# A change to a kernel

A Trainium2 kernel in raw Bass. Each change is traced through the code before it is run; then its result is given, and at the end why.

## The inputs

From the reference program:

~~~python
D_MODEL = 1024
BATCH = 1
SEQ = 256
DEPTH = 1
D_FF = 2816
F_GROUPS = 4
F_GROUP_CH = 128
F_WIDTH = F_GROUPS * F_GROUP_CH
DA_HEADS = 4
DA_HEAD_DIM = 64
DA_V_DIM = 2 * DA_HEAD_DIM
QK_WIDTH = DA_HEADS * 2 * DA_HEAD_DIM
V_WIDTH = DA_HEADS * DA_V_DIM
GATE_WIDTH = 2 * D_MODEL
IN_WIDTH = F_WIDTH + 2 * QK_WIDTH + V_WIDTH + GATE_WIDTH
REL_BUCKETS = 32
REL_MAX_DIST = 128
Q_BLOCK = 128
NORM_EPS = 1e-6
SUBLN_EPS = 1e-5
DEPTH_2 = 2
CHUNK = 64
N_A_LAYERS = DEPTH_2 // 2
N_B_LAYERS = DEPTH_2 - N_A_LAYERS
A_WIDTH = 2 * D_MODEL
A_GROUP_LEN = 128
A_HEAD_CH = 128
A_HEADS = A_WIDTH // A_HEAD_CH
B_HEAD_DIM = 64
B_HEADS = D_MODEL // B_HEAD_DIM
B_WIDTH = B_HEADS * B_HEAD_DIM
B_PREV_CHUNKS = 8
B_BAND = (B_PREV_CHUNKS + 1) * CHUNK
B_LEFT_PAD = B_PREV_CHUNKS * CHUNK
REL_CLIP = 256
N_REL = 2 * REL_CLIP + 1
EPS = 1e-6
NEG_INF = -1e30
_drawn_inputs = setup_inputs
def setup_inputs(seed=0):
    out = dict(first_inputs(seed))
    for name, value in second_inputs(seed + 1).items():
        if name != "x":
            out[name + "_2"] = value
    return out
def setup_inputs(seed=0):
    import zlib
    import numpy as np
    out = dict(_drawn_inputs(seed))
    spreads = {}
    factors = {'ffn1_norm': 4.879,
     'mix_norm': 2.947,
     'lambda_k1': 8.0,
     'lambda_q2': 8.0,
     'subln_g': 7.006,
     'ffn2_norm': 6.946,
     'a_norm_g_2': 3.753,
     'a_ln_g_2': 8.0,
     'a_ln_b_2': 8.0,
     'kv_norm_g_2': 8.0,
     'b_norm_g_2': 8.0,
     'final_norm_g_2': 2.843}
    for name, (base, spread) in spreads.items():
        noise = np.random.default_rng([zlib.crc32(name.encode()), seed]).standard_normal(out[name].shape)
        drawn = base * np.exp(spread * noise) if base else spread * noise
        out[name] = __import__('jax').numpy.asarray(drawn.astype(out[name].dtype))
    for name, factor in factors.items():
        out[name] = (out[name] * factor).astype(out[name].dtype)
    return out
~~~

## The kernel

This version passes the check below. Parts that the changes do not touch are left out, as marked.

~~~python
from contextlib import ExitStack
import numpy as np
import concourse.bass as bass
from concourse import mybir
from concourse.alu_op_type import AluOpType as ALU
P = 128
TOK = 256
NT = TOK // P
D = 1024
KD = D // P
BC = 256
FF = 2816
NF = FF // BC
HEADS1, VDIM1, DH = 4, 128, 64
HEADS2 = 16
AW = 2048
CHUNK = 64
# ... lines 18 to 21 left out
BUCKETS = list(range(15, -1, -1)) + list(range(17, 32))
STEPS = [1 - n for n in N_FROM[::-1]] + N_FROM
NSTEP = len(STEPS)
# ... lines 25 to 43 left out
NTH = {b: n for n, b in enumerate(BLOCKS)}
NB = len(BLOCKS)
NRAW, NHL = 4, 4
LEAD = 3
LANDED, _of_slot = [], [0] * NRAW
for _n, _b in enumerate(BLOCKS):
    _of_slot[_n % NRAW] += 32 if _b[1] == "yab" else 16
# ... lines 51 to 61 stand in the diff
GAINS = ["ffn1_norm", "mix_norm", "ffn2_norm", "final_norm", "a_norm_g_2", "kv_norm_g_2", "b_norm_g_2",
         "final_norm_g_2"]
def rows_done(g, t, half=1):
    return 2 * UNITS.index((g, t)) + half + 1
def squares_done(g, t):
    return 2 * [u for u in UNITS if u[0] != 6].index((g, t)) + 2
SEMS = {
# ... lines 69 to 72 left out
    "ident": "identity (2 steps)", "half": "the exponent -1/2",
    "acc_end": "banks of ACC that TensorE has ended (3 a phase; the last one counts in used)",
    "res": "half rows of X that took ACC", "ssq": "half rows squared", "var": "variances for GpSimd",
# ... lines 76 to 82 stand in the diff
    "bias_dve": "VectorE's sums (3 heads a step)", "bias_acc": "GpSimd's additions for head 3",
    "bias_out": "heads 0 and 1 -> SBUF",
    "lam": "VectorE's steps of lambda", "lam_act": "exponentials of lambda",
    "m_q": "Q -> SBUF", "m_k": "K -> SBUF", "m_v": "V -> SBUF", "m_uf": "Fourier input -> SBUF",
    "m_s": "score banks", "m_add": "bias added", "m_max": "row maxima", "m_neg": "negated maxima",
    "m_exp": "exponentials", "m_rcp": "1 / row sums", "m_c2": "lambda / row sum", "m_t2": "second softmax scaled",
    "m_attn": "attention rows", "m_pT_ps": "attention transposed", "m_pT": "and in SBUF", "m_pv": "attention * V",
    "m_on": "o -> SBUF", "m_sq": "o squared", "m_ssq": "sums of o squared", "m_onn": "o normalised (4 a step)",
# ... lines 91 to 100 stand in the diff
    "b_pT_ps": "probabilities transposed (3)", "b_pTa": "banks G, U of them in SBUF (2)", "b_pTb": "bank R",
    "b_pv": "probabilities * V", "b_oz": "o / row sum (2)", "b_sz": "silu(z)", "b_ozz": "o * silu(z)",
    "b_ozT": "and transposed",
}
def build(nc, T, out):
    f32, f32r, i32 = mybir.dt.float32, mybir.dt.float32r, mybir.dt.int32
    ACT, AX = mybir.ActivationFunctionType, mybir.AxisListType
    ctx = ExitStack()
    with ctx:
        KB = 1024
        cursor = [-(-nc.sbuf_base // 64) * 64]
        def at(name, cols, dt, offset):
            return nc.alloc_sbuf_tensor_at(name, [P, cols], dt, offset=offset)
# ... lines 114 to 122 left out
        X = sb("residual", NT * D)
        XN = sb("xn", NT * D)
        xn1 = cursor[0] - 4 * D
        HH_LAST, HL_LAST = at("h_hi_last", 512, f32r, xn1), at("h_lo_last", 512, f32r, xn1 + 2 * KB)
        XT = [sb("xT_hi", KD * TOK, f32r), sb("xT_lo", KD * TOK, f32r)]
        GAIN = [sb("gain0", D), sb("gain1", D)]
        SA, SB, H = sb("stage_a", 512), sb("stage_b", 512), sb("h", 512)
        HH, HL = sb("h_hi", 512, f32r), sb("h_lo", 512, f32r)
        OSQ = at("o_squared", 512, f32, cursor[0] - 2 * KB)
        IDENT = sb("ident", P)
        ST = sb("stats", 112)
        HALF = sb("minus_half", 4)
        r0 = region(16 * KB)
        XK = [at("xTk_hi", KD * TOK, f32r, r0), at("xTk_lo", KD * TOK, f32r, r0 + 8 * KB)]
        FT = [at("fourierT_hi", 4 * TOK, f32r, r0), at("fourierT_lo", 4 * TOK, f32r, r0 + 4 * KB)]
        OT = [at("attnT_hi", 4 * TOK, f32r, r0 + 8 * KB), at("attnT_lo", 4 * TOK, f32r, r0 + 12 * KB)]
        VG = at("v_gelu", NT * AW, f32, r0)
        a0 = region(44 * KB)
# ... lines 141 to 152 left out
        SGN = [at(f"bias_sign{b}", 512, f32, r0 + b * 2 * KB) for b in range(4)]
        BASE = at("bias_base", HEADS1, f32, a0 + 43 * KB + 512)
# ... lines 155 to 172 stand in the diff
            return ap.rearrange("p (a c) -> p a c", a=a)
        def fbc(ap, n):
# ... lines 175 to 204 left out
        def hi(act, n):
            if n < NB:
                act.wait_ge(full[n % NRAW], LANDED[n])
                if n >= NHL:
                    act.wait_ge(S["used"], n - NHL + 1)
                act.activation(HI[n % NHL][:, :], RAW[n % NRAW][:, :], ACT.Copy).then_inc(S["hi"], 1)
        def lo(dve, n):
            if n < NB:
                dve.wait_ge(S["hi"], n + 1)
                dve.tensor_tensor(LO[n % NHL][:, :], RAW[n % NRAW][:, :], HI[n % NHL][:, :].bitcast(f32),
                                  ALU.subtract).then_inc(S["lo"], 1)
        def lo_half(dve, n, half):
            if half == 0:
                dve.wait_ge(S["hi"], n + 1)
            c = slice(half * KD * BC // 2, (half + 1) * KD * BC // 2)
            op = dve.tensor_tensor(LO[n % NHL][:, c], RAW[n % NRAW][:, c], HI[n % NHL][:, c].bitcast(f32), ALU.subtract)
            if half:
                op.then_inc(S["lo"], 1)
# ... lines 223 to 228 left out
        def to_features(pe, n, bank, x, k0=0, nk=KD, half_way=0):
# ... lines 230 to 241 left out
        def to_tokens(pe, n, bank, x, tiles=range(NT), half_way=0, ks=range(KD)):
# ... lines 243 to 257 left out
        def contract_part(pe, ph, i, t, halves=(0, 1)):
# ... lines 259 to 275 left out
        def contract_last(pe, ph, q=None):
# ... lines 277 to 289 left out
        def transposes(pe, q, t):
            g = q if q < 3 else q + 1
            for half in range(2):
                b = 2 * t + half
                pe.wait_ge(S["xn"], rows_done(g, t, half))
                for k in range(4):
                    c = t * D + (4 * half + k) * P
                    end = pe.transpose(xt_bank(q, b)[:, k * P:(k + 1) * P], XN[:, c:c + P], IDENT[:, :])
                end.then_inc(S["xt_ps"], 1)
        def pe_ffn(pe, ph, q, after=None):
# ... lines 300 to 433 left out
        def pe_gates(pe):
# ... lines 435 to 469 left out
            for i in range(2, 4):
# ... lines 471 to 473 left out
                if i == 2:
# ... lines 475 to 524 stand in the diff
            for bank, heads in ((G, (0, 2)), (U, (1, 3))):
# ... lines 526 to 530 left out
                end.then_inc(S["b_s"], 1)
            pe.wait_ge(S["hl"], H0["chunk"] + i)
# ... lines 533 to 562 left out
        def b_ozT(pe, i):
            pe.wait_ge(S["b_ozz"], i + 1)
            for r in range(2):
                for qt in range(NT):
                    end = pe.transpose(R[:, r * TOK + qt * P:r * TOK + (qt + 1) * P],
# ... lines 568 to 574 stand in the diff
                if i == 0:
                    pe.wait_ge(S["xt_lo"], 16 + 1)
                    to_tokens(pe, n, M, XK, (0,), half_way=16 + 2)
                    transposes(pe, 4, 1)
                    pe.wait_ge(S["xt_lo"], 16 + 3)
                    to_tokens(pe, n, M, XK, (1,), half_way=16 + 4).then_inc(S["used"], 1)
# ... lines 581 to 622 left out
        def half_row(t, c):
            return slice(t * D + c * 512, t * D + (c + 1) * 512)
        def square(act, g, t, c):
            act.activation(SA[:, :] if (t, c) == (1, 0) else XN[:, half_row(t, c)], X[:, half_row(t, c)], ACT.Square,
                           scale=D ** -0.5,
                           accum_out=ST[:, 4 * g + 2 * t + c:4 * g + 2 * t + c + 1]).then_inc(S["ssq"], 1)
        def variance(dve, g, t):
            dve.wait_ge(S["ssq"], squares_done(g, t))
            c = RS_COL["norm", g, t][0]
            k = 4 * g + 2 * t
            dve.tensor_scalar(ST[:, c:c + 1], ST[:, k:k + 1], ST[:, k + 1:k + 2], 1e-6, ALU.add,
                              ALU.add).then_inc(S["var"], 1)
# ... lines 635 to 637 left out
            pool.tensor_tensor(ST[:, c:c + w], ST[:, c:c + w], HALF[:, 0:w], ALU.pow).then_inc(S["rsqrt"], 1)
        def rows(dve, g, t, dst, rstd_of=None):
            what = ("norm", g if rstd_of is None else rstd_of, t)
            c = RS_COL[what][0]
            dve.wait_ge(S["rsqrt"], RS_ORDER.index(what) + 1)
            dve.wait_ge(S[f"gain{g % 2}"], 16 * (g // 2 + 1))
            for n in range(2):
                dve.scalar_tensor_tensor(out=dst[:, half_row(t, n)], in0=X[:, half_row(t, n)], scalar=ST[:, c:c + 1],
                                         in1=GAIN[g % 2][:, n * 512:(n + 1) * 512], op0=ALU.mult,
                                         op1=ALU.mult).then_inc(S["xn"], 1)
        def add_acc(dve, t, c, scale):
            dve.scalar_tensor_tensor(out=X[:, half_row(t, c)], in0=ACC[2 * t + c][:, :], scalar=scale,
                                     in1=X[:, half_row(t, c)], op0=ALU.mult, op1=ALU.add).then_inc(S["res"], 1)
# ... lines 651 to 653 left out
        def xt_hi(act, q, x, b):
            act.wait_ge(S["xt_ps"], 4 * q + b + 1)
            act.activation(xt_dst(x[0], b), v3(xt_bank(q, b)[:, :], 4), ACT.Copy).then_inc(S["xt_hi"], 1)
        def xt_lo(dve, q, x, b):
# ... lines 658 to 660 left out
        def h_hi(act, ph, i):
            if 0 < i < COUNT[ph] - 1:
                act.wait_ge(S["used"], NTH[ph, CONTRACT[ph], i - 1] + 1)
            if (ph, i) == ("ffn2", 0):
                act.wait_ge(S["hT"], 1)
                act.activation(HH[:, :], M[:, :], ACT.Copy).then_inc(S["hh"], 1)
                return
            act.wait_ge(S["h"], H0[ph] + i + 1)
            act.activation(h_parts(ph, i)[0][:, :], H[:, :], ACT.Copy).then_inc(S["hh"], 1)
        def act_norm(act, r, g, q=None, x=None):
            for t, c in ((0, 0), (0, 1), (1, 0), (1, 1)):
                if q is not None and (t, c) == (1, 0):
                    xt_hi(act, q, x, 0)
                act.wait_ge(S["res"], 4 * r + 2 * t + c + 1)
                square(act, g, t, c)
            if q is not None:
                for b in range(1, 4):
                    xt_hi(act, q, x, b)
        def act_turn(act, r, g, q, x, n):
            hi(act, n + 1)
            for t in range(NT):
                for c in range(2):
                    act.wait_ge(S["res"], 4 * r + 2 * t + c + 1)
                    square(act, g, t, c)
                hi(act, n + 2 + t)
                xt_hi(act, q, x, 2 * t)
                xt_hi(act, q, x, 2 * t + 1)
        def act_ffn(act, ph):
            for i in range(NF):
                n = NTH[ph, "gate", i]
                bias = ph == "ffn1"
# ... lines 692 to 708 left out
                if 0 < i < NF - 1:
                    h_hi(act, ph, i)
                    hi(act, n + 2 + LEAD)
# ... lines 712 to 719 stand in the diff
                act.wait_ge(S["m_neg"], 2 * j + b // 2 + 1)
                for s in range(2):
                    o = XN[:, b * 512 + s * TOK:b * 512 + (s + 1) * TOK]
                    act.activation(o, o, ACT.Exp, bias=ST[:, 80 + 2 * b + s:81 + 2 * b + s],
                                   accum_out=ST[:, 88 + 2 * b + s:89 + 2 * b + s]).then_inc(S["m_exp"], 1)
        def t1_act(act, n):
            act.wait_ge(S["m_t1_ps"], n)
            act.activation(SA[:, :], M[:, :], ACT.Copy).then_inc(S["m_t1a"], 1)
# ... lines 728 to 757 left out
        def act_mixin(act):
# ... lines 759 to 776 left out
            m_pT_act(act, 0)
# ... lines 778 to 783 stand in the diff
            n = NTH["gates", "ga", 0]
            def gate_a(i):
                act.wait_ge(S["used"], NTH["gates", "ga", i] + 1)
                act.wait_ge(S["h"], H0["gates"] + i)
                act.activation(SA[:, :], G[:, :], ACT.Sigmoid).then_inc(S["silu"], 1)
# ... lines 789 to 818 left out
            hi(act, n + 15)
# ... lines 820 to 869 stand in the diff
            act.wait_ge(S["b_pT_ps"], 3 * i + 2)
            act.activation(PTB[:, 512:1024], U[:, :], ACT.Copy).then_inc(S["b_pTa"], 1)
        def h_hi_chunk(act, i):
            act.wait_ge(S["b_ozT"], i + 1)
            if 0 < i < 3:
                act.wait_ge(S["used"], NTH["chunk", "bout", i - 1] + 1)
            act.activation(h_parts("chunk", i)[0][:, :], R[:, :], ACT.Copy).then_inc(S["hh"], 1)
        def act_chunk(act):
            for i in range(4):
                n = NTH["chunk", "v", i]
                act.wait_ge(S["used"], n + 1)
# ... lines 881 to 887 stand in the diff
                else:
                    act.wait_ge(S["h"], H0["chunk"])
                act.activation(SB[:, :], G[:, :], ACT.Copy).then_inc(S["b_k"], 1)
                hi(act, n + 1 + LEAD)
                act.wait_ge(S["used"], n + 3)
                act.activation(GAIN[0][:, 0:512], U[:, :], ACT.Copy, scale=DH ** -0.5).then_inc(S["b_q"], 1)
                if i:
                    h_hi_chunk(act, i - 1)
                for c in range(8):
# ... lines 897 to 900 left out
                    act.activation(o, o, ACT.Exp, bias=ST[:, 80 + c:81 + c],
                                   accum_out=ST[:, 88 + c:89 + c]).then_inc(S["b_exp"], 1)
# ... lines 903 to 915 left out
        def h_lo(dve, ph, i):
            dve.wait_ge(S["hh"], H0[ph] + i + 1)
            a, b = h_parts(ph, i)
            src = M if (ph, i) == ("ffn2", 0) else H
            dve.tensor_tensor(b[:, :], src[:, :], a[:, :].bitcast(f32), ALU.subtract).then_inc(S["hl"], 1)
        def dve_turn(dve, r, g, q, ph, scale, x, n):
# ... lines 922 to 941 left out
        def dve_residual(dve, r, g, ph, scale, dst):
# ... lines 943 to 953 left out
        def dve_norm1(dve, q, g, x):
            xt_lo(dve, q, x, 0)
            variance(dve, g, 1)
            xt_lo(dve, q, x, 1)
            rows(dve, g, 1, XN)
            xt_lo(dve, q, x, 2)
            xt_lo(dve, q, x, 3)
# ... lines 961 to 1023 left out
        def bias_out(act):
            act.wait_ge(S["bias_dve"], 3 * NSTEP)
            for h, bank in enumerate((M, R)):
                act.activation(B1_OF[:, :, h, :], v3(bank[:, :], NT), ACT.Copy).then_inc(S["bias_out"], 1)
# ... lines 1028 to 1139 left out
            dve.tensor_scalar(r, r, 1.0 / VDIM1, 1e-5, ALU.mult, ALU.add).then_inc(S["var"], 1)
# ... lines 1141 to 1166 left out
        def dve_gates(dve):
            n = NTH["gates", "ga", 0]
            def gated(i):
                dve.wait_ge(S["yab_f"], i + 1)
                dve.wait_ge(S["silu"], H0["gates"] + i + 1)
                dve.tensor_tensor(SA[:, :], M[:, :], SA[:, :], ALU.mult).then_inc(S["gated_f"], 1)
                dve.wait_ge(S["used"], NTH["gates", "yab", i] + 1)
                dve.wait_ge(S["act_b"], i + 1)
                dve.tensor_tensor(SB[:, :], R[:, :], SB[:, :], ALU.mult).then_inc(S["gated_o"], 1)
                dve.wait_ge(S["gated_f"], i + 1)
                dve.wait_ge(S["gated_o"], i + 1)
                dve.wait_ge(S["hl"], H0["gates"] + i)
                dve.tensor_tensor(H[:, :], SA[:, :], SB[:, :], ALU.add).then_inc(S["h"], 1)
# ... lines 1180 to 1199 left out
            for c in range(14, 17):
                lo(dve, n + c)
# ... lines 1202 to 1268 stand in the diff
            hb = HB[:, i * 4 * TOK:(i + 1) * 4 * TOK].rearrange("p (h k) -> p h k", h=4)
            for n, bank in enumerate((G, U)):
                dve.wait_ge(S["b_s"], 4 * i + n + 1)
                dve.tensor_tensor(v3(XN[:, 0:D], 4)[:, n::2, ::-1], v3(bank[:, :], 2)[:, :, ::-1], hb[:, n::2, :],
                                  ALU.add).then_inc(S["b_add"], 1)
            dve.wait_ge(S["b_add"], 3 * i + 2)
            dve.tensor_reduce(ST[:, 80:84], v3(XN[:, 0:D], 4), AX.X, ALU.max).then_inc(S["b_max"], 1)
# ... lines 1276 to 1284 left out
        def b_oz_dve(dve, i):
# ... lines 1286 to 1292 left out
            dve.tensor_tensor(H[:, :], H[:, :], SA[:, :], ALU.mult).then_inc(S["b_ozz"], 1)
        def b_hl_dve(dve, i):
            dve.wait_ge(S["hh"], H0["chunk"] + i + 1)
            a, b = h_parts("chunk", i)
            dve.tensor_tensor(b[:, :], R[:, :], a[:, :].bitcast(f32), ALU.subtract).then_inc(S["hl"], 1)
        def b_pT_dve(dve, i):
            dve.wait_ge(S["b_pT_ps"], 3 * i + 3)
# ... lines 1300 to 1319 stand in the diff
                else:
                    dve.wait_ge(S["b_hb"], 16)
                    dve.memset(v3(HB[:, :], HEADS2)[0:CHUNK, :, 0:CHUNK], NEG).then_inc(S["b_mask"], 1)
# ... lines 1323 to 1325 left out
                dve.reciprocal(ST[:, 88:96], ST[:, 88:96]).then_inc(S["b_rcp"], 1)
# ... lines 1327 to 1336 left out
        def pool_bias(pool):
            for s in range(1, NSTEP):
                pool.wait_ge(S["bias_prod"], s + 1)
                pool.wait_ge(S["lo"], AFTER_LO[s])
                if s > 1:
# ... lines 1342 to 1348 stand in the diff
        block = ctx.enter_context(nc.Block())
        @block.sync
        def _(sp):
            for t in range(NT):
                sp.dma_start(X[:, t * D:(t + 1) * D], T["x"][0, t * P:(t + 1) * P, :]).then_inc(S[f"x_in{t}"], 16)
# ... lines 1354 to 1357 left out
            for m, name in enumerate(("lambda_q1", "lambda_k1", "lambda_q2", "lambda_k2")):
                sp.dma_start(LQ[:, m * DH:(m + 1) * DH], T[name][0].partition_broadcast(P)).then_inc(S["const_in"], 16)
            sp.dma_start(SUBG[:, :], T["subln_g"][0].partition_broadcast(P)).then_inc(S["const_in"], 16)
            sp.dma_start(CC[:, :], T["dft_ch"]).then_inc(S["const_in"], 16)
            sp.dma_start(CS[:, :].rearrange("p (t c k) -> p t c k", t=NT, c=2), T["dft_tok"]).then_inc(S["const_in"], 16)
            for n in range(LEAD, NB):
                b = BLOCKS[n - LEAD]
                if b == ("gates", "ga", 0):
# ... lines 1366 to 1372 stand in the diff
                    load_gain(sp, 6)
                load_block(sp, n)
            load_gain(sp, 7)
            rows_out = out[0].rearrange("(t p) (n c) -> t n p c", p=P, n=2)
            for t in range(NT):
                for n in range(2):
                    sp.wait_ge(S["xn"], rows_done(7, t, n))
# ... lines 1380 to 1382 left out
        def _(pool):
            pool.memset(IDENT[:, :], 0.0).then_inc(S["ident"], 1)
            pool.memset(HALF[:, :], -0.5).then_inc(S["half"], 1)
            pool.wait_ge(S["ident"], 1)
            pool.affine_select(out=IDENT[:, :], in_=IDENT[:, :], compare_op=ALU.not_equal, fill=1.0, base=0,
                               pattern=[[-1, P]], channel_multiplier=1).then_inc(S["ident"], 1)
            pool.wait_ge(S["half"], 1)
# ... lines 1390 to 1414 stand in the diff
            src = bass.AP(T["b_rel_bias_2"].tensor, P + 1, [[1, P], [NREL2, HEADS2], [1, TOK]])
            pool.dma_start(v3(HB[:, :], HEADS2), src).then_inc(S["b_hb"], 16)
# ... lines 1417 to 1419 left out
        def _(act):
# ... lines 1421 to 1440 left out
            act_turn(act, 0, 1, 1, XT, NTH["mixin", "v", 0])
            act_mixin(act)
# ... lines 1443 to 1452 stand in the diff
            act_norm(act, 4, 7)
        @block.vector
        def _(dve):
# ... lines 1456 to 1466 left out
            dve_ffn(dve, "ffn1")
# ... lines 1468 to 1473 stand in the diff
            variance(dve, 7, 1)
            rows(dve, 7, 1, XN)
        @block.tensor
        def _(pe):
            pe.wait_ge(S["ident"], 2)
# ... lines 1479 to 1485 stand in the diff
    import concourse.bacc as bacc
# ... lines 1487 to 1495 left out
    parts = [arrays.pop(name).reshape(AW // BC, BC) for name in ("a_ln_g_2", "a_ln_b_2", "a_b_s_2")]
    arrays["a_par"] = np.concatenate(parts, axis=1)
    nc = bacc.Bacc("TRN2", target_bir_lowering=False, num_devices=1)
    T = {name: nc.dram_tensor("in_" + name, a.shape, mybir.dt.from_np(a.dtype), kind="ExternalInput").ap()
# ... lines 1500 to 1504 left out
~~~

## The check

Each version is built for the chip and then run in the instruction-level simulator with its race detector on. The run must end, and the outputs must be finite and agree with the reference within bounds. A version can fail by a data race, a semaphore race, a deadlock, NaN or inf, wrong values, a read of memory that it has not written, or a refusal by the build. The simulator fills memory that was never written with NaN and refuses most reads of bytes that still belong to an earlier tile. The race detector takes semaphore waits and drains, with what follows from them, as order. Queue order serves between TensorE's matmuls and transposes, except in the row-tile case below; on another engine it does not order a compute instruction's write after an earlier compute instruction's read, whatever the distance. It also counts as data races, when nothing orders them, two engines on one PSUM bank and 32-partition quadrant, reads included; two matmuls from different row tiles of one tiling mode into one bank and quadrant; and two Pool instructions in which different Q7 cores both read or both write the same 16 partitions, the cores being counted from each operand's start partition. A wait on an engine's compute instruction covers its earlier compute instructions. Most reads of SBUF or PSUM bytes last written under another tensor's name are refused, padding included.

## Change 1, to the kernel above

~~~diff
--- before.py
+++ after.py
@@ -51,11 +51,11 @@
     LANDED.append(_of_slot[_n % NRAW])
 H0 = {"ffn1": 0, "gates": 11, "ffn2": 15, "gmlp": 26, "chunk": 34}
 ACT_B0 = {"gates": 0, "gmlp": 4}
-UNITS = [(0, 0), (0, 1), (1, 0), (1, 1), (2, 0), (2, 1), (3, 0), (4, 0), (3, 1), (4, 1),
+UNITS = [(0, 0), (0, 1), (1, 0), (1, 1), (2, 0), (2, 1), (4, 0), (4, 1), (3, 0), (3, 1),
          (5, 0), (5, 1), (6, 0), (6, 1), (7, 0), (7, 1)]
 RS_COL = {("norm", g, t): (32 + 2 * g + t, 1) for g in (0, 1) for t in range(NT)}
 RS_COL |= {("head", 0): (74, 4), ("head", 1): (74, 4)}
-RS_COL |= {("norm", g, t): (32 + 2 * g + t, 1) for g, t in UNITS if g in (2, 3, 4)}
+RS_COL |= {("norm", 2, t): (36 + t, 1) for t in range(NT)} | {("pair", t): (38 + 2 * t, 2) for t in range(NT)}
 RS_COL |= {("ln",): (72, 2)}
 RS_COL |= {("norm", g, t): (32 + 2 * g + t, 1) for g in (5, 7) for t in range(NT)}
 RS_ORDER = list(RS_COL)
@@ -76,7 +76,7 @@
     "rsqrt": "powers by GpSimd", "xn": "half rows normalised", "xt_ps": "banks of transposed rows",
     "xt_hi": "their hi parts", "xt_lo": "their lo parts", "out_done": "output stored",
     "silu": "first gate (bank G) -> SA", "act_b": "second gate (bank U) -> SB", "h": "h in SBUF",
-    "hh": "hi part of h", "hl": "lo part of h", "hT": "h of token-major blocks transposed",
+    "warm": "tables loaded ahead", "hh": "hi part of h", "hl": "lo part of h", "hT": "h of token-major blocks transposed",
     "yab_f": "Fourier half of a yab block multiplied", "gated_f": "Fourier branch gated", "gated_o": "attention branch gated",
     "bias_pos": "positions, bucket table and steps loaded", "bias_rel": "steps of bias_prepare",
     "bias_sign": "ScalarE's signs of key - query - step", "bias_prod": "its products of them with head 3's rises",
@@ -91,10 +91,12 @@
     "m_oT": "o transposed", "m_oT_hi": "its hi part", "m_oT_lo": "its lo part",
     "m_t1_ps": "channel DFT", "m_t1a": "token tile 0 of it in SBUF", "m_t1b": "token tile 1",
     "m_ft_ps": "token DFT", "m_ft_hi": "its hi part", "m_ft_lo": "its lo part",
-    "a_v": "v after gelu", "a_mu": "steps of its mean", "a_sq": "sums of (v - mean)^2", "a_zero": "W_s^T masked part",
+    "a_xg": "half rows of X times the final norm's gain", "a_pair": "steps of the two norms' variances",
+    "a_v": "v after gelu", "a_bn": "its statistics by 256", "a_mv": "its mean and variance (a token tile each)",
+    "a_mu": "its negated mean", "a_zero": "W_s^T masked part",
     "a_par": "LayerNorm parameters loaded", "a_ws": "W_s loaded", "a_wt_ps": "W_s transposed",
-    "a_wt": "and in SBUF (2 parts)", "a_vn": "v normalised (2 tiles)", "a_vg": "times gain", "a_vs": "plus bias",
-    "a_mix": "tokens mixed", "a_zu": "b_s added (2 tiles)", "a_mx": "times silu(z)",
+    "a_wt": "and in SBUF (2 parts)", "a_vg": "(v - mean) * gain (2 tiles)", "a_vs": "v after LayerNorm (2 tiles)",
+    "a_mix": "tokens mixed", "a_zu": "b_s added", "a_ss": "gelu(u) * silu(z)",
     "b_hb": "relative bias loaded", "b_mask": "chunk mask in it", "b_k": "K -> SBUF", "b_q": "Q -> SBUF",
     "b_v": "V -> SBUF", "b_s": "score banks (4 an iteration)", "b_add": "bias added (3)", "b_max": "row maxima (2)",
     "b_neg": "negated maxima (2)", "b_exp": "exponentials (8)", "b_rcp": "1 / row sums",
@@ -155,18 +157,17 @@
         STAB = at("step_table", NSTEP * 5, f32, a0 + 39 * KB)
         RBI = at("rel_bias", 32 * HEADS1, f32, a0 + 39 * KB + 704)
         POS = at("positions", 3 * TOK + 8, i32, a0 + 40 * KB + 256)
-        APAR = at("ln_slices", 3 * BC, f32, a0)
-        WS = at("ws", 2 * P, f32, a0 + 3 * KB)
-        WT = at("wsT", 2 * P, f32, a0 + 4 * KB)
-        VN = at("v_norm", 512, f32, a0 + 5 * KB)
-        VL = at("v_ln", 512, f32, a0 + 7 * KB)
-        MX = at("mixed", 512, f32, a0 + 9 * KB)
+        APAR = [at(f"ln_slices{b}", 3 * BC, f32, a0 + 3 * b * KB) for b in range(2)]
+        WS = at("ws", 2 * P, f32, a0 + 6 * KB)
+        WT = at("wsT", 2 * P, f32, a0 + 7 * KB)
+        VL = [at(f"v_ln{b}", 512, f32, a0 + 8 * KB + 2 * b * KB) for b in range(2)]
+        MX = at("mixed", 512, f32, a0 + 12 * KB)
+        BST = at("v_stats", NT * 8 * 6, f32, a0 + 14 * KB)
         HB = at("bias2", HEADS2 * TOK, f32, a0)
         PTB = at("probsT1", 4 * 2 * P, f32, a0 + 16 * KB)
         G, U, M, R = [ctx.enter_context(nc.psum_tensor(n, [P, 512], f32)) for n in ("pG", "pU", "pM", "pR")]
         ACC = [ctx.enter_context(nc.psum_tensor(f"pAcc{i}", [P, 512], f32)) for i in range(4)]
         XBANK, XBANK_M = (G, U, M, R), (G, U, R, ACC[0])
-        VSUM = ST[:, 96:112]
         S = {n: ctx.enter_context(nc.semaphore("s_" + n)) for n in SEMS}
         full = [ctx.enter_context(nc.semaphore(f"s_full{s}")) for s in range(NRAW)]
         def v3(ap, a):
@@ -475,50 +476,61 @@
                     contract(pe, "gates", 1)
             contract_last(pe, "gates", 2)
         def pe_gmlp(pe):
-            transposes(pe, 3, 0)
             n = NTH["vgate", "v", 0]
-            pe.wait_ge(S["lo"], n + 1)
-            pe.wait_ge(S["xt_lo"], 12 + 1)
-            to_tokens(pe, n, ACC[0], XT, (0,), half_way=12 + 2)
-            transposes(pe, 3, 1)
-            pe.wait_ge(S["lo"], n + 2)
-            to_tokens(pe, n + 1, ACC[1], XT, (0,))
+            for c in range(3):
+                pe.wait_ge(S["lo"], n + c + 1)
+                if c == 0:
+                    pe.wait_ge(S["xt_lo"], 12 + 1)
+                    to_tokens(pe, n, ACC[0], XT, (0,), half_way=12 + 2)
+                elif c == 1:
+                    to_tokens(pe, n + 1, ACC[1], XT, (0,))
+                else:
+                    pe.wait_ge(S["res"], 12)
+                    to_tokens(pe, n + 2, ACC[2], XT, (0,), ks=range(0, 4))
+                    transposes(pe, 3, 1)
+                    to_tokens(pe, n + 2, ACC[2], XT, (0,), ks=range(4, KD))
             pe.wait_ge(S["xt_lo"], 12 + 3)
-            to_tokens(pe, n, ACC[0], XT, (1,), half_way=12 + 4).then_inc(S["used"], 1)
-            for c in range(1, 8):
-                n = NTH["vgate", "v", c]
-                pe.wait_ge(S["lo"], n + 1)
+            for c in range(3):
+                to_tokens(pe, n + c, ACC[c], XT, (1,), half_way=0 if c else 12 + 4).then_inc(S["used"], 1)
+            for c in range(3, 8):
+                pe.wait_ge(S["lo"], n + c + 1)
                 if c >= 4:
                     pe.wait_ge(S["a_v"], 2 * (c - 4 + 1))
-                to_tokens(pe, n, ACC[c % 4], XT, (1,) if c == 1 else (0, 1)).then_inc(S["used"], 1)
-            for i in range(8):
-                n = NTH["gmlp", "z", i]
-                pe.wait_ge(S["lo"], n + 1)
-                pe.wait_ge(S["silu"], H0["gmlp"] + i)
-                to_features(pe, n, G, XT).then_inc(S["used"], 1)
+                to_tokens(pe, n + c, ACC[c % 4], XT).then_inc(S["used"], 1)
+            def w_s_transposed(i):
                 pe.wait_ge(S["a_ws"], 16 * (i + 1))
                 if i:
                     pe.wait_ge(S["a_wt"], 2 * i)
                 for h in range(2):
                     end = pe.transpose(R[:, h * P:(h + 1) * P], WS[:, h * P:(h + 1) * P], IDENT[:, :])
                 end.then_inc(S["a_wt_ps"], 1)
-                n = NTH["gmlp", "u", i]
-                pe.wait_ge(S["lo"], n + 1)
-                pe.wait_ge(S["act_b"], ACT_B0["gmlp"] + i)
-                to_features(pe, n, U, XT).then_inc(S["used"], 1)
-                pe.wait_ge(S["a_vs"], i + 1)
+            def mix(i):
+                pe.wait_ge(S["a_vs"], 2 * (i + 1))
                 pe.wait_ge(S["a_wt"], 2 * (i + 1))
                 if i:
-                    pe.wait_ge(S["a_mx"], i)
+                    pe.wait_ge(S["a_zu"], i)
                 for h in range(2):
                     for g in range(NT):
                         end = pe.matmul(M[:, h * TOK + g * P:h * TOK + (g + 1) * P],
-                                        VL[:, g * BC + h * P:g * BC + (h + 1) * P], WT[:, h * P:(h + 1) * P],
+                                        VL[i % 2][:, g * BC + h * P:g * BC + (h + 1) * P], WT[:, h * P:(h + 1) * P],
                                         start=True, stop=True)
                 end.then_inc(S["a_mix"], 1)
+            for i in range(8):
+                n = NTH["gmlp", "z", i]
+                pe.wait_ge(S["lo"], n + 1)
+                pe.wait_ge(S["silu"], H0["gmlp"] + i)
+                to_features(pe, n, G, XT).then_inc(S["used"], 1)
+                if i == 1:
+                    mix(0)
+                w_s_transposed(i)
+                pe.wait_ge(S["lo"], n + 2)
+                pe.wait_ge(S["act_b"], ACT_B0["gmlp"] + i)
+                to_features(pe, n + 1, U, XT).then_inc(S["used"], 1)
+                if i:
+                    mix(i)
                 if 0 < i < 7:
                     contract(pe, "gmlp", i - 1)
-            contract_last(pe, "gmlp")
+            contract_last(pe, "gmlp", 4)
         def b_scores(pe, i):
             pe.wait_ge(S["b_k"], i + 1)
             pe.wait_ge(S["b_q"], i + 1)
@@ -568,7 +580,6 @@
                                        H[:, qt * BC + r * P:qt * BC + (r + 1) * P], IDENT[:, :])
             end.then_inc(S["b_ozT"], 1)
         def pe_chunk(pe):
-            transposes(pe, 4, 0)
             for i in range(4):
                 n = NTH["chunk", "v", i]
                 pe.wait_ge(S["lo"], n + 1)
@@ -712,8 +723,8 @@
                     if bias:
                         bias_sign(act, step_at(i, 2))
                         bias_sign(act, step_at(i, 3))
-                if bias and i == NF - 2:
-                    bias_out(act)
+            if ph == "ffn1":
+                bias_out(act)
             h_hi(act, ph, NF - 1)
         def m_softmax_act(act, j):
             for b in range(4):
@@ -778,6 +789,7 @@
             ft_act(act, 0)
             hi(act, n + 10)
             m_softmax_act(act, 1)
+            warm(act, 0, ACT.Sigmoid)
             m_uf_act(act, 1)
             hi(act, n + 11)
         def act_gates(act):
@@ -820,50 +832,62 @@
             gate_b(3)
             hi(act, n + 16)
             h_hi(act, "gates", 3)
-        def act_gmlp(act):
-            for t, c in ((0, 0), (0, 1), (1, 0), (1, 1)):
+        def warm(act, n, func):
+            if n:
+                act.wait_ge(S["warm"], n)
+            act.activation(ST[:, 111:112], HALF[:, 0:1], func).then_inc(S["warm"], 1)
+        def act_pair(act, n):
+            hi(act, n + 1)
+            def square_to(m, src, k):
+                if m > 1:
+                    act.wait_ge(S["ssq"], 12 + m - 1)
+                act.activation((SA, SB)[m % 2][:, :], src, ACT.Square, scale=D ** -0.5,
+                               accum_out=ST[:, k:k + 1]).then_inc(S["ssq"], 1)
+            def square_x(m, t, c):
                 act.wait_ge(S["res"], 8 + 2 * t + c + 1)
-                square(act, 3, t, c)
-                if (t, c) == (1, 1):
-                    xt_hi(act, 3, XT, 0)
-                    xt_hi(act, 3, XT, 1)
-                if c:
-                    for half in range(2):
-                        act.wait_ge(S["xn"], rows_done(3, t, half))
-                        square(act, 4, t, half)
+                square_to(m, X[:, half_row(t, c)], 12 + 2 * t + c)
+            def square_xg(m, t, c):
+                act.wait_ge(S["a_xg"], 2 * t + c + 1)
+                square_to(m, XN[:, half_row(t, c)], 16 + 2 * t + c)
+            for c in range(2):
+                square_x(2 * c, 0, c)
+                square_xg(2 * c + 1, 0, c)
+            hi(act, n + 2)
+            xt_hi(act, 3, XT, 0)
+            xt_hi(act, 3, XT, 1)
+            square_x(4, 1, 0)
+            hi(act, n + 3)
+            square_x(5, 1, 1)
+            square_xg(6, 1, 0)
+            square_xg(7, 1, 1)
             xt_hi(act, 3, XT, 2)
             xt_hi(act, 3, XT, 3)
+        def act_gmlp(act):
             for c in range(8):
                 n = NTH["vgate", "v", c]
                 act.wait_ge(S["used"], n + 1)
                 for t in range(NT):
                     act.activation(VG[:, t * AW + c * BC:t * AW + (c + 1) * BC], ACC[c % 4][:, t * BC:(t + 1) * BC],
-                                   ACT.Gelu_apprx_tanh,
-                                   accum_out=VSUM[:, t * 8 + c:t * 8 + c + 1]).then_inc(S["a_v"], 1)
-                if c == 7:
-                    act.wait_ge(S["a_mu"], 2)
-                    for t in range(NT):
-                        if t:
-                            act.wait_ge(S["a_sq"], t)
-                        act.activation(XN[:, :], VG[:, t * AW:(t + 1) * AW], ACT.Square, bias=ST[:, 70 + t:71 + t],
-                                       accum_out=ST[:, 72 + t:73 + t]).then_inc(S["a_sq"], 1)
-                hi(act, n + LEAD)
+                                   ACT.Gelu_apprx_tanh).then_inc(S["a_v"], 1)
+                hi(act, n + 4)
             for i in range(8):
                 n = NTH["gmlp", "z", i]
+                if i > 1:
+                    hi(act, n + 3)
                 act.wait_ge(S["used"], n + 1)
                 act.wait_ge(S["h"], H0["gmlp"] + i)
                 act.activation(SA[:, :], G[:, :], ACT.Silu).then_inc(S["silu"], 1)
-                hi(act, n + LEAD)
+                warm(act, 1 + 2 * i, ACT.Gelu_apprx_tanh)
+                if i != 1:
+                    hi(act, n + 4)
                 act.wait_ge(S["used"], n + 2)
                 act.activation(SB[:, :], U[:, :], ACT.Gelu_apprx_tanh).then_inc(S["act_b"], 1)
-                if i in (0, 7):
-                    h_hi(act, "gmlp", i)
-                hi(act, n + 1 + LEAD)
-                if i:
-                    if i < 7:
-                        h_hi(act, "gmlp", i)
-                    hi(act, n + 2 + LEAD)
-            hi(act, NTH["gmlp", "aout", 7] + LEAD)
+                if i < 7:
+                    warm(act, 2 + 2 * i, ACT.Silu)
+                    hi(act, n + 5)
+                if i == 0:
+                    hi(act, n + 6)
+                h_hi(act, "gmlp", i)
         def b_pT_act(act, i):
             act.wait_ge(S["b_pT_ps"], 3 * i + 1)
             act.activation(PTB[:, 0:512], G[:, :], ACT.Copy).then_inc(S["b_pTa"], 1)
@@ -881,7 +905,8 @@
                 if i:
                     act.wait_ge(S["b_pv"], i)
                 act.activation(XN[:, 1536:2048], M[:, :], ACT.Copy).then_inc(S["b_v"], 1)
-                hi(act, n + LEAD)
+                if i:
+                    hi(act, n + LEAD)
                 act.wait_ge(S["used"], n + 2)
                 if i:
                     act.wait_ge(S["b_s"], 4 * i)
@@ -1202,67 +1227,138 @@
             gated(3)
             h_lo(dve, "gates", 3)
             dve_turn(dve, 1, 2, 2, "gates", 1.0, XT, n + 16)
-        def dve_gmlp(dve):
-            n = NTH["vgate", "v", 0]
-            dve_residual(dve, 2, 3, "ffn2", 0.5, X)
-            variance(dve, 3, 1)
+        def dve_pair(dve, n):
+            def times_gain(t, c):
+                dve.wait_ge(S["res"], 8 + 2 * t + c + 1)
+                dve.wait_ge(S["gain1"], 16 * 2)
+                dve.tensor_tensor(XN[:, half_row(t, c)], X[:, half_row(t, c)], GAIN[1][:, c * 512:(c + 1) * 512],
+                                  ALU.mult).then_inc(S["a_xg"], 1)
+            def variances(t):
+                v1, v2 = ST[:, 38 + 2 * t:39 + 2 * t], ST[:, 39 + 2 * t:40 + 2 * t]
+                x0, x1, g0, g1 = (ST[:, k + 2 * t:k + 2 * t + 1] for k in (12, 13, 16, 17))
+                dve.wait_ge(S["ssq"], 12 + 4 * t + 3)
+                dve.tensor_scalar(v1, x0, x1, 1e-6, ALU.add, ALU.add).then_inc(S["a_pair"], 1)
+                dve.wait_ge(S["a_pair"], 2 * t + 1)
+                dve.tensor_scalar(v2, v1, 1e-6, g0, ALU.mult, ALU.add).then_inc(S["a_pair"], 1)
+                dve.wait_ge(S["a_pair"], 2 * t + 2)
+                dve.wait_ge(S["ssq"], 12 + 4 * t + 4)
+                dve.tensor_scalar(v2, v2, g1, None, ALU.add).then_inc(S["var"], 1)
+            def both_norms(t):
+                dve.wait_ge(S["rsqrt"], RS_ORDER.index(("pair", t)) + 1)
+                dve.wait_ge(S["gain0"], 16 * 3)
+                for c in range(2):
+                    o = XN[:, half_row(t, c)]
+                    dve.scalar_tensor_tensor(out=o, in0=o, scalar=ST[:, 39 + 2 * t:40 + 2 * t],
+                                             in1=GAIN[0][:, c * 512:(c + 1) * 512], op0=ALU.mult,
+                                             op1=ALU.mult).then_inc(S["xn"], 1)
+            lo_half(dve, n + 1, 0)
+            for c in range(2):
+                dve.wait_ge(S["acc_end"], 6 + c + 1)
+                add_acc(dve, 0, c, 0.5)
+                times_gain(0, c)
+            lo_half(dve, n + 1, 1)
+            variances(0)
+            both_norms(0)
+            lo_half(dve, n + 2, 0)
+            dve.wait_ge(S["acc_end"], 6 + 3)
+            add_acc(dve, 1, 0, 0.5)
             xt_lo(dve, 3, XT, 0)
             xt_lo(dve, 3, XT, 1)
-            rows(dve, 3, 1, X)
-            lo(dve, n - 2 + LEAD)
-            variance(dve, 4, 1)
-            rows(dve, 4, 1, XN)
+            dve.wait_ge(S["used"], NTH["ffn2", "down", NF - 1] + 1)
+            add_acc(dve, 1, 1, 0.5)
+            times_gain(1, 0)
+            times_gain(1, 1)
+            lo_half(dve, n + 2, 1)
+            variances(1)
+            both_norms(1)
+            lo_half(dve, n + 3, 0)
             xt_lo(dve, 3, XT, 2)
             xt_lo(dve, 3, XT, 3)
-            lo(dve, n - 1 + LEAD)
-            for c in range(7):
-                lo(dve, n + c + LEAD)
-            dve.wait_ge(S["a_v"], 16)
-            mu, var = ST[:, 70:72], ST[:, 72:74]
-            dve.tensor_reduce(mu, v3(VSUM, 2), AX.X, ALU.add).then_inc(S["a_mu"], 1)
-            dve.wait_ge(S["a_mu"], 1)
-            dve.tensor_scalar(mu, mu, -1.0 / AW, None, ALU.mult).then_inc(S["a_mu"], 1)
-            dve.wait_ge(S["a_sq"], 2)
-            dve.tensor_scalar(var, var, 1.0 / AW, 1e-6, ALU.mult, ALU.add).then_inc(S["var"], 1)
-            dve.wait_ge(S["rsqrt"], RS_ORDER.index(("ln",)) + 1)
-            dve.memset(v3(WT[:, :], 2)[CHUNK:P, :, 0:CHUNK], 0.0).then_inc(S["a_zero"], 1)
-            lo(dve, n + 7 + LEAD)
-            for i in range(8):
-                n = NTH["gmlp", "z", i]
+            lo_half(dve, n + 3, 1)
+            for t in range(NT):
+                for c in range(2):
+                    o = X[:, half_row(t, c)]
+                    dve.scalar_tensor_tensor(out=o, in0=o, scalar=ST[:, 38 + 2 * t:39 + 2 * t],
+                                             in1=GAIN[1][:, c * 512:(c + 1) * 512], op0=ALU.mult,
+                                             op1=ALU.mult).then_inc(S["xn"], 1)
+        def dve_gmlp(dve):
+            b3 = v3(BST[:, :], NT * 8)
+            def v_stats(c):
+                for t in range(NT):
+                    dve.wait_ge(S["a_v"], 2 * c + t + 1)
+                    dve.bn_stats(b3[:, t * 8 + c, :], v3(VG[:, :], NT)[:, t, c * BC:(c + 1) * BC]).then_inc(S["a_bn"], 1)
+            def v_ln(i):
+                if i > 1:
+                    dve.wait_ge(S["a_mix"], i - 1)
+                dve.wait_ge(S["a_par"], 16 * (i + 1))
+                par, x = APAR[i % 2], VL[i % 2]
+                for t in range(NT):
+                    dve.scalar_tensor_tensor(out=x[:, t * BC:(t + 1) * BC], in0=v3(VG[:, :], NT)[:, t, i * BC:(i + 1) * BC],
+                                             scalar=ST[:, 70 + t:71 + t], in1=par[:, 0:BC], op0=ALU.add,
+                                             op1=ALU.mult).then_inc(S["a_vg"], 1)
+                if i == 0:
+                    dve.wait_ge(S["rsqrt"], RS_ORDER.index(("ln",)) + 1)
+                for t in range(NT):
+                    dve.wait_ge(S["a_vg"], 2 * i + t + 1)
+                    o = x[:, t * BC:(t + 1) * BC]
+                    dve.scalar_tensor_tensor(out=o, in0=o, scalar=ST[:, 72 + t:73 + t], in1=par[:, BC:2 * BC],
+                                             op0=ALU.mult, op1=ALU.add).then_inc(S["a_vs"], 1)
+            def w_s(i):
                 if i:
                     dve.wait_ge(S["a_mix"], i)
-                    dve.wait_ge(S["a_vg"], i)
-                for t in range(NT):
-                    dve.tensor_scalar(VN[:, t * BC:(t + 1) * BC], v3(VG[:, :], NT)[:, t, i * BC:(i + 1) * BC],
-                                      ST[:, 70 + t:71 + t], ST[:, 72 + t:73 + t], ALU.add,
-                                      ALU.mult).then_inc(S["a_vn"], 1)
                 dve.wait_ge(S["a_wt_ps"], i + 1)
                 r3, w3 = v3(R[:, 0:2 * P], 2), v3(WT[:, :], 2)
                 dve.tensor_copy(w3[0:CHUNK, :, :], r3[0:CHUNK, :, :]).then_inc(S["a_wt"], 1)
                 dve.tensor_copy(w3[CHUNK:P, :, CHUNK:P], r3[CHUNK:P, :, CHUNK:P]).then_inc(S["a_wt"], 1)
-                lo(dve, n + LEAD)
+            def gated(i):
+                dve.wait_ge(S["silu"], H0["gmlp"] + i + 1)
+                dve.wait_ge(S["act_b"], ACT_B0["gmlp"] + i + 1)
+                dve.tensor_tensor(SB[:, :], SB[:, :], SA[:, :], ALU.mult).then_inc(S["a_ss"], 1)
                 dve.wait_ge(S["a_mix"], i + 1)
-                dve.wait_ge(S["a_par"], 16 * (i + 1))
                 m4, x4 = (v[:, :].rearrange("p (h g t) -> p h g t", h=2, g=NT) for v in (M, MX))
-                for g in range(NT):
-                    dve.tensor_tensor(x4[:, :, g, :], m4[:, :, g, :], v3(APAR[:, 2 * BC:3 * BC], 2),
-                                      ALU.add).then_inc(S["a_zu"], 1)
-                dve.wait_ge(S["a_zu"], 2 * i + 2)
-                dve.wait_ge(S["silu"], H0["gmlp"] + i + 1)
-                dve.tensor_tensor(MX[:, :], MX[:, :], SA[:, :], ALU.mult).then_inc(S["a_mx"], 1)
-                dve.wait_ge(S["act_b"], ACT_B0["gmlp"] + i + 1)
-                dve.wait_ge(S["a_mx"], i + 1)
+                b_s = v3(APAR[i % 2][:, 2 * BC:3 * BC], 2).unsqueeze(2).broadcast_to([P, 2, NT, P])
+                dve.tensor_tensor(x4, m4, b_s, ALU.add).then_inc(S["a_zu"], 1)
+                dve.wait_ge(S["a_ss"], i + 1)
+                dve.wait_ge(S["a_zu"], i + 1)
                 dve.wait_ge(S["hl"], H0["gmlp"] + i)
                 dve.tensor_tensor(H[:, :], MX[:, :], SB[:, :], ALU.mult).then_inc(S["h"], 1)
-                if i in (0, 7):
+            n = NTH["vgate", "v", 0]
+            for c in range(7):
+                v_stats(c)
+                lo(dve, n + 4 + c)
+            v_stats(7)
+            dve.wait_ge(S["a_bn"], 16)
+            for t in range(NT):
+                dve.bn_aggr(ST[:, 96 + 2 * t:98 + 2 * t], BST[:, t * 48:(t + 1) * 48]).then_inc(S["a_mv"], 1)
+            dve.wait_ge(S["a_mv"], 2)
+            mv = v3(ST[:, 96:100], NT)
+            dve.tensor_scalar(ST[:, 72:74], mv[:, :, 1], 1e-6, None, ALU.add).then_inc(S["var"], 1)
+            dve.tensor_scalar(ST[:, 70:72], mv[:, :, 0], -1.0, None, ALU.mult).then_inc(S["a_mu"], 1)
+            dve.memset(v3(WT[:, :], 2)[CHUNK:P, :, 0:CHUNK], 0.0).then_inc(S["a_zero"], 1)
+            dve.wait_ge(S["a_mu"], 1)
+            v_ln(0)
+            lo(dve, n + 11)
+            w_s(0)
+            n = NTH["gmlp", "z", 0]
+            lo(dve, n + 4)
+            v_ln(1)
+            lo(dve, n + 5)
+            gated(0)
+            h_lo(dve, "gmlp", 0)
+            w_s(1)
+            lo(dve, n + 6)
+            for i in range(1, 8):
+                n = NTH["gmlp", "z", i]
+                gated(i)
+                if i < 7:
+                    v_ln(i + 1)
+                    lo(dve, n + 5)
                     h_lo(dve, "gmlp", i)
-                if i < 7:
-                    lo(dve, n + 1 + LEAD)
-                if 0 < i < 7:
+                    lo(dve, n + 6)
+                    w_s(i + 1)
+                    lo(dve, n + 7)
+                else:
                     h_lo(dve, "gmlp", i)
-                    lo(dve, n + 2 + LEAD)
-                elif i == 7:
-                    lo(dve, n + 1 + LEAD)
         def b_after_v(dve, i):
             if i:
                 dve.wait_ge(S["b_pT_ps"], 3 * i)
@@ -1300,20 +1396,17 @@
             dve.tensor_copy(GAIN[0][:, 512:1024], R[:, :]).then_inc(S["b_pTb"], 1)
         def dve_chunk(dve):
             n = NTH["chunk", "v", 0]
-            dve_residual(dve, 3, 5, "gmlp", 1.0, XN)
-            dve_norm1(dve, 4, 5, XK)
-            lo(dve, n - 2 + LEAD)
+            dve_turn(dve, 3, 5, 4, "gmlp", 1.0, XK, n)
             for t in range(NT):
                 dve.wait_ge(S["xt_ps"], 16 + 2 * t + 2)
                 rows(dve, 6, t, XN, rstd_of=5)
             for b in range(4):
                 xt_lo(dve, 5, XT, b)
-            lo(dve, n - 1 + LEAD)
             for i in range(4):
                 n = NTH["chunk", "v", i]
                 if i:
                     b_oz_dve(dve, i - 1)
-                lo(dve, n + LEAD)
+                    lo(dve, n + LEAD)
                 lo(dve, n + 1 + LEAD)
                 if i:
                     b_hl_dve(dve, i - 1)
@@ -1342,7 +1435,7 @@
                     pool.wait_ge(S["bias_acc"], s - 1)
                 pool.tensor_tensor(B1_OF[:, :, 3, :], B1_OF[:, :, 3, :], v3(PROD[s % 2], NT), ALU.add).then_inc(S["bias_acc"], 1)
         def load_ln_params(pool, i):
-            pool.dma_start(APAR[:, :], T["a_par"][i, :].partition_broadcast(P)).then_inc(S["a_par"], 16)
+            pool.dma_start(APAR[i % 2][:, :], T["a_par"][i, :].partition_broadcast(P)).then_inc(S["a_par"], 16)
         def load_w_s(pool, i):
             ws = T["a_w_s_2"][0].rearrange("(n h) t s -> t n h s", h=2)
             pool.dma_start(v3(WS[:, :], 2), ws[:, i, :, :]).then_inc(S["a_ws"], 16)
@@ -1366,7 +1459,7 @@
                     load_gain(sp, 2)
                 elif b == ("ffn2", "gate", 0):
                     load_gain(sp, 3)
-                elif b == ("vgate", "v", 0):
+                elif b == ("ffn2", "gate", 1):
                     load_gain(sp, 4)
                 elif b == ("gmlp", "z", 0):
                     load_gain(sp, 5)
@@ -1390,25 +1483,19 @@
             power(pool, ("norm", 0, 0))
             power(pool, ("norm", 0, 1))
             pool_bias(pool)
-            for what in RS_ORDER[2:RS_ORDER.index(("norm", 4, 1)) + 1]:
+            for what in RS_ORDER[2:RS_ORDER.index(("pair", 1)) + 1]:
                 power(pool, what)
             pool.wait_ge(S["res"], 12)
             load_ln_params(pool, 0)
+            load_ln_params(pool, 1)
             load_w_s(pool, 0)
             power(pool, ("ln",))
-            for i in range(8):
-                pool.wait_ge(S["a_vn"], 2 * i + 2)
-                pool.wait_ge(S["a_par"], 16 * (i + 1))
-                g = APAR[:, 0:BC].unsqueeze(1).broadcast_to([P, NT, BC])
-                b = APAR[:, BC:2 * BC].unsqueeze(1).broadcast_to([P, NT, BC])
-                pool.tensor_tensor(v3(VL[:, :], NT), v3(VN[:, :], NT), g, ALU.mult).then_inc(S["a_vg"], 1)
-                pool.wait_ge(S["a_vg"], i + 1)
-                pool.tensor_tensor(v3(VL[:, :], NT), v3(VL[:, :], NT), b, ALU.add).then_inc(S["a_vs"], 1)
-                if i < 7:
-                    pool.wait_ge(S["a_wt_ps"], i + 1)
-                    load_w_s(pool, i + 1)
-                    pool.wait_ge(S["a_mx"], i + 1)
-                    load_ln_params(pool, i + 1)
+            for i in range(7):
+                pool.wait_ge(S["a_wt_ps"], i + 1)
+                load_w_s(pool, i + 1)
+                if i < 6:
+                    pool.wait_ge(S["a_zu"], i + 1)
+                    load_ln_params(pool, i + 2)
             power(pool, ("norm", 5, 0))
             power(pool, ("norm", 5, 1))
             pool.wait_ge(S["res"], 16)
@@ -1443,10 +1530,9 @@
             act_gates(act)
             act_turn(act, 1, 2, 2, XT, NTH["ffn2", "gate", 0])
             act_ffn(act, "ffn2")
-            hi(act, NTH["vgate", "v", 1])
-            hi(act, NTH["vgate", "v", 2])
+            act_pair(act, NTH["vgate", "v", 0])
             act_gmlp(act)
-            act_norm(act, 3, 5, 4, XK)
+            act_turn(act, 3, 5, 4, XK, NTH["chunk", "v", 0])
             for b in range(4):
                 xt_hi(act, 5, XT, b)
             act_chunk(act)
@@ -1468,6 +1554,7 @@
             dve_mixin(dve)
             dve_gates(dve)
             dve_ffn(dve, "ffn2")
+            dve_pair(dve, NTH["vgate", "v", 0])
             dve_gmlp(dve)
             dve_chunk(dve)
             dve_residual(dve, 4, 7, "chunk", 1.0, XN)
@@ -1479,7 +1566,7 @@
             pe_ffn(pe, "ffn1", 0, 1)
             pe_mixin(pe)
             pe_gates(pe)
-            pe_ffn(pe, "ffn2", 2)
+            pe_ffn(pe, "ffn2", 2, 3)
             pe_gmlp(pe)
             pe_chunk(pe)
 def kernel(**inputs):
~~~

### Trace

1. Hunks in order.
- UNITS puts (4,t) before (3,t). RS_COL gets two-column "pair" entries.
- SEMS gains `warm`, `a_xg`, `a_pair`, `a_bn`, `a_mv`, `a_ss`.
- Region a0: two `APAR`, two `VL`, and `BST`. `VSUM` goes.
- `pe_gmlp`: three vgate blocks per tile, `mix` one turn later. `transposes(pe, 4, 0)` moves into `contract_last`.
- ACT: `bias_out` moved; `warm` on ST column 111; `act_pair`; new `hi` schedule.
- DVE: `dve_pair`, bn statistics, LayerNorm in `v_ln`, `gated`, and `dve_turn` for chunk.
- Pool: `load_ln_params` into `APAR[i % 2]`, two issued ahead; the LayerNorm arithmetic goes.
- SP: gain 4 is loaded at ("ffn2","gate",1).

2. Does the fused norm compute the same thing? Let v1 = mean(x²)+1e-6 and G = mean((x·g3)²). The second norm's factor times the first is (G + 1e-6·v1)^-0.5. `variances` forms v1·1e-6 + g0 + g1, and the power covers columns 38+2t and 39+2t. The algebra agrees.

3. Square counts. Twelve precede the pair. For t=0 the order is m0=x0, m1=xg0, m2=x1, m3=xg1; v1 needs m0 and m2 and waits 15, and g1 waits 16. For t=1, m4 and m5 are x, m6 and m7 xg; the waits are 19 and 20. SA/SB reuse at m waits 12+m-1, which is completion of m-2. The total is 20 before norm 5, equal to `squares_done`'s basis.

4. xn counts. `both_norms` writes units (4,0) and (4,1), then the X rows give (3,0) and (3,1): the new UNITS order. `transposes` with q=3 uses g=4. In-place XN writes follow ssq 16 and 20, so ACT has read them. `HH_LAST` and `HL_LAST` occupy XN's second 4 KiB; `times_gain(1, c)` follows the wait on the last down block's `used`, so the matmuls have read them.

5. Could dve_pair, act_pair and PE lock up? ACT does hi(n+1), the t=0 squares, hi(n+2), two `xt_hi`, square (1,0), hi(n+3). DVE takes lo(n+1), tile 0, half of lo(n+2), add_acc(1,0), two `xt_lo`, and so on. PE waits lo up to n+3 before `transposes(pe, 3, 1)`; lo(n+2) ends before `both_norms(1)`. PE reaches the transposes and `xt_lo` 2 and 3 follow. No cycle in the printed lines; `contract_last`'s body is left out.

6. Block order in gmlp, with Z for z0: z1=Z+2, z2=Z+5, z7=Z+20, next phase at Z+24. ACT's hi runs Z+3 from vgate, then Z+4, 5, 6; i=1 gives Z+7; i=2 gives 8, 9, 10; i=7 gives 23, 24. DVE's lo gives 3, 4, 5, 6; i=1 gives 7, 8, 9; i=6 gives 22, 23, 24. The counts match. The printed gates call to `dve_turn`, after lo to n+16, fits n+1 to n+3; chunk then starts at n+4.

7. Does the delayed `mix` deadlock? At i=0 DVE reaches `gated(0)`, needing a_mix 1. PE gives it after z1, whose lo (Z+2) is done and whose silu wait is 27, given by ACT's first Silu. mix(1) needs a_wt 4, and w_s(1) follows gated(0). At i=2, lo(Z+8) needs aout0 used, which is PE's contract 0. It advances.

8. Buffer reuse. VL[(i+1)%2] waits for mix(i-1). WT waits a_mix. MX at i is rewritten after silu(i), which waited h of i-1, so the earlier H multiply has read it. M waits a_zu. SB in place is read only by H. APAR[i%2] is reloaded after a_zu i+1, past its readers `v_ln(i)` and the b_s read. BST ends at a0+14 KiB+384 bytes, clear of PTB at 16 KiB.

9. bn statistics: six values per 256 columns, 48 per tile, written before `bn_aggr` under wait a_bn 16. Mean and variance are waited through a_mv 2, the negated mean through a_mu 1, the power through rsqrt. `warm` counts run 0, then 1+2i and 2+2i, contiguous. HALF is covered by earlier powers. Other users of ST column 111, if any, are left out.

10. Semaphore a_par. Pool now issues `load_ln_params(pool, 0)` and `load_ln_params(pool, 1)` back to back, with nothing between. Both do `.then_inc(S["a_par"], 16)`. DVE's `v_ln(0)` executes `dve.wait_ge(S["a_par"], 16 * (i + 1))`, so it waits for 16. Is the 16 certain to be load 0's? The Trainium skill's DMA page says a semaphore counts up to 16 engines that finish independently, and that two DMAs in flight on one semaphore can make up the first one's count between them. Same-queue issue does not order completion. So 8 from load 0 and 8 from load 1 satisfy the wait with `APAR[0]` partly unloaded.

11. Does another wait close it? Before `v_ln(0)` DVE waits a_v, a_bn, a_mv and a_mu; none comes from either load. The later rsqrt wait comes from Pool's power, which neither waits on nor follows the DMA completions. Load 1 is not held until DVE has seen 16. In the version before, load i+1 waited for a_mx i+1, after Pool itself had waited a_par 16(i+1), so only one was in flight.

12. The later trips. `gated(1)` gives a_zu 2, which releases load 3 while `v_ln(2)`, next on DVE, waits 48 for load 2. Load 2 was issued after a_zu 1 and no one need have waited for it. Loads 2 and 3 can be in flight together there too. By contrast a_ws is harmless: load_w_s(i+1) follows a_wt_ps i+1, whose transposes waited for the previous load. `x_in{t}`, `full` per slot and `gain0`/`gain1` use separate semaphores.

13. Weighing: the arithmetic, ring counts and slot reuse close on printed lines. The one open place is a_par, where the wait for 16 can be met by increments of either of two unordered DMAs, on the first LayerNorm block already. It is structural and reported whatever the simulated timing. The forecast is a semaphore race at `v_ln(0)`'s wait on a_par.

Verdict before the run: it fails with a semaphore race (chance of passing: 14 in 100).

### Result

The version failed with a semaphore race.

~~~text
SemaphoreRace: DVE (I-2647) waits for semaphore $175 s_a_par >= 16, which can be met by Pool (I-581) (incremented it to 16) and also by Pool (I-582) (incremented it to 32): on hardware the wait may pass after either.
~~~

## Trying a fix

Step 10 found it: I-581 and I-582 are likely `load_ln_params(pool, 0)` and `(pool, 1)`, either able to bring `s_a_par` to I-2647's 16. One semaphore per `APAR` buffer is one cure; that also mends step 12's later pairs and keeps the two loads ahead.

~~~diff
--- before.py
+++ after.py
@@ -95,5 +95,6 @@
     "a_v": "v after gelu", "a_bn": "its statistics by 256", "a_mv": "its mean and variance (a token tile each)",
     "a_mu": "its negated mean", "a_zero": "W_s^T masked part",
-    "a_par": "LayerNorm parameters loaded", "a_ws": "W_s loaded", "a_wt_ps": "W_s transposed",
+    "a_par0": "LayerNorm parameters loaded, even slices", "a_par1": "odd slices",
+    "a_ws": "W_s loaded", "a_wt_ps": "W_s transposed",
     "a_wt": "and in SBUF (2 parts)", "a_vg": "(v - mean) * gain (2 tiles)", "a_vs": "v after LayerNorm (2 tiles)",
     "a_mix": "tokens mixed", "a_zu": "b_s added", "a_ss": "gelu(u) * silu(z)",
@@ -1291,5 +1292,5 @@
                 if i > 1:
                     dve.wait_ge(S["a_mix"], i - 1)
-                dve.wait_ge(S["a_par"], 16 * (i + 1))
+                dve.wait_ge(S[f"a_par{i % 2}"], 16 * (i // 2 + 1))
                 par, x = APAR[i % 2], VL[i % 2]
                 for t in range(NT):
@@ -1436,5 +1437,5 @@
                 pool.tensor_tensor(B1_OF[:, :, 3, :], B1_OF[:, :, 3, :], v3(PROD[s % 2], NT), ALU.add).then_inc(S["bias_acc"], 1)
         def load_ln_params(pool, i):
-            pool.dma_start(APAR[i % 2][:, :], T["a_par"][i, :].partition_broadcast(P)).then_inc(S["a_par"], 16)
+            pool.dma_start(APAR[i % 2][:, :], T["a_par"][i, :].partition_broadcast(P)).then_inc(S[f"a_par{i % 2}"], 16)
         def load_w_s(pool, i):
             ws = T["a_w_s_2"][0].rearrange("(n h) t s -> t n h s", h=2)
~~~

Each semaphore now has one load in flight: load i+2 waits for `a_zu` i+1, which DVE gives only after `v_ln(i)` has waited for load i. Each parity gets four loads, so the waits run 16 to 64. The patch takes one more semaphore, which should fit. Remaining risks are a left-out use of the old name and a second fault hidden behind this one, such as in the ring or in column 111; the printed counts close, so a pass is likely. Chance of passing: 83 in 100.

The patched version passed the check.

The run confirms that the race is gone and that nothing else in the version fails the check; the patched version was not run on a chip. The patch cures the fault: each parity's count can be met by one load alone. No wait is added on Pool, so loads 0 and 1 still go out back to back. It gives up one more semaphore. No other printed line shows the slip.

## Why change 1 failed

The deciding rule is on the Trainium skill's DMA page: a DMA runs on up to 16 engines that finish independently, so two DMAs in flight on one semaphore can fill each other's count. Before the change, Pool's own waits left only one load in flight. A chip would be exposed too: the page reports stale reads on trn2 from this sharing, though this kernel was not run on one.

The trace in hindsight. The forecast was right. Step 10 decided it, and step 11 rightly found no other wait holding load 1 back. Step 12's later pair, loads 2 and 3, holds when recounted.

Step 6 holds too: `lo(dve, n + 11)` is block Z+3, since vgate has eight blocks, and the calls reach Z+6 just after `w_s(1)`. Step 1 is false in "`mix` one turn later" beyond the first block: only `mix(0)` moves to the next turn, and from i=1 on `mix(i)` stays in turn i. Step 7 places `lo(Z+8)` at i=2, but DVE calls it in its trip i=1; ACT's `hi` of that block comes at i=2. Neither slip changes the conclusion.

Step 5 rested on the left-out body of `contract_last`, and step 9 on any other users of column 111. The patched version's pass settles those doubts for the simulator.

To carry over. When a change double-buffers a DMA target and issues the second load before the first is waited for, check that the two loads do not increment one semaphore whose lower count a consumer waits on.
